# A change to a kernel

A Trainium2 kernel in Tile. Each change is traced through the code before it is run; then its result is given, and at the end why.

## The inputs

From the reference program:

~~~python
D_MODEL = 1024
BATCH = 1
SEQ = 256
DEPTH = 2
GRID_W = 64
CTX_LEN = 256
NA_HEAD_DIM = 64
NA_HEADS = (D_MODEL // 2) // NA_HEAD_DIM
NA_W = NA_HEADS * NA_HEAD_DIM
NA_WIN_R = 8
NA_WIN_C = 16
GDN_HEAD_DIM = 128
GDN_HEADS = (D_MODEL - NA_W) // GDN_HEAD_DIM
GDN_W = GDN_HEADS * GDN_HEAD_DIM
MIX_W = NA_W + GDN_W
GDN_CONV = 5
GDN_CHUNK = 64
ROPE_BASE = 10000.0
D_FF = 4 * D_MODEL
IN_COLS = 3 * NA_W + 4 * GDN_W + 4 * GDN_HEADS
N_MOD = 6
LN_EPS = 1e-5
NORM_EPS = 1e-6
DEEPNORM_ALPHA = (2 * DEPTH) ** 0.25
DEEPNORM_BETA = (8 * DEPTH) ** -0.25
kernel_name = 'hybrid_na_gdn_diffusion_block'
_drawn_inputs = setup_inputs
def setup_inputs(seed: int = 0) -> dict:
    key = jax.random.key(seed)
    ks = jax.random.split(key, 20)
    f32 = jnp.float32
    nrm = lambda k, s: jax.random.normal(k, s, f32)
    x = nrm(ks[0], (BATCH, SEQ, D_MODEL))
    c = nrm(ks[1], (BATCH, D_MODEL))
    ctx = nrm(ks[2], (BATCH, CTX_LEN, D_MODEL))
    c_ctx = nrm(ks[3], (D_MODEL,))
    w_ada = nrm(ks[4], (DEPTH, D_MODEL, N_MOD * D_MODEL)) * (0.5 * D_MODEL ** -0.5)
    b_ada = 0.02 * nrm(ks[5], (DEPTH, N_MOD * D_MODEL))
    w_in = nrm(ks[6], (DEPTH, D_MODEL, IN_COLS)) * D_MODEL ** -0.5
    conv_w = nrm(ks[7], (DEPTH, GDN_CONV, 3 * GDN_W)) * GDN_CONV ** -0.5
    a_log = jnp.log(jax.random.uniform(ks[8], (DEPTH, 2, GDN_HEADS), f32, minval=1.0, maxval=16.0))
    dt = jnp.exp(jax.random.uniform(ks[9], (DEPTH, 2, GDN_HEADS), f32,
                                    minval=math.log(1e-3), maxval=math.log(1e-1)))
    dt_bias = dt + jnp.log(-jnp.expm1(-dt))
    gdn_norm_w = 1.0 + 0.02 * nrm(ks[10], (DEPTH, GDN_HEAD_DIM))
    rpb = 0.02 * nrm(ks[11], (DEPTH, NA_HEADS, 2 * NA_WIN_R - 1, 2 * NA_WIN_C - 1))
    w_out = nrm(ks[12], (DEPTH, MIX_W, D_MODEL)) * (MIX_W ** -0.5 * DEEPNORM_BETA)
    ln1_g = 1.0 + 0.02 * nrm(ks[13], (DEPTH, D_MODEL))
    ln1_b = 0.02 * nrm(ks[14], (DEPTH, D_MODEL))
    w_mlp1 = nrm(ks[15], (DEPTH, D_MODEL, D_FF)) * D_MODEL ** -0.5
    w_mlp2 = nrm(ks[16], (DEPTH, D_FF, D_MODEL)) * (D_FF ** -0.5 * DEEPNORM_BETA)
    ln2_g = 1.0 + 0.02 * nrm(ks[17], (DEPTH, D_MODEL))
    ln2_b = 0.02 * nrm(ks[18], (DEPTH, D_MODEL))
    return {'x': x, 'c': c, 'ctx': ctx, 'c_ctx': c_ctx, 'w_ada': w_ada, 'b_ada': b_ada, 'w_in': w_in,
            'conv_w': conv_w, 'a_log': a_log, 'dt_bias': dt_bias, 'gdn_norm_w': gdn_norm_w, 'rpb': rpb,
            'w_out': w_out, 'ln1_g': ln1_g, 'ln1_b': ln1_b, 'w_mlp1': w_mlp1, 'w_mlp2': w_mlp2,
            'ln2_g': ln2_g, 'ln2_b': ln2_b}
def setup_inputs(seed=0):
    import zlib
    import numpy as np
    out = dict(_drawn_inputs(seed))
    spreads = {}
    factors = {'ctx': 3.495, 'b_ada': 3.369, 'a_log': 4.198, 'gdn_norm_w': 39.977, 'rpb': 200.0}
    for name, (base, spread) in spreads.items():
        noise = np.random.default_rng([zlib.crc32(name.encode()), seed]).standard_normal(out[name].shape)
        drawn = base * np.exp(spread * noise) if base else spread * noise
        out[name] = jnp.asarray(drawn.astype(out[name].dtype))
    for name, factor in factors.items():
        out[name] = (out[name] * factor).astype(out[name].dtype)
    return out
~~~

## The kernel

This version passes the check below. Parts that the changes do not touch are left out, as marked.

~~~python
import math
from contextlib import ExitStack
import numpy as np
import concourse.bass as bass
import concourse.bacc as _bacc
import concourse.tile as _tile
from concourse import mybir
from concourse.bass_utils import run_bass_kernel_spmd as _run
from concourse._compat import with_exitstack
F32 = mybir.dt.float32
F32R = mybir.dt.float32r
I32 = mybir.dt.int32
# ... lines 13 to 16 left out
L = 2
D = 1024
KT = 8
# ... lines 20 to 26 left out
C_ID, C_U, C_L, C_MA, C_MB, C_MC, C_CM, C_COS, C_SIN, C_END = 0, 128, 256, 384, 512, 640, 768, 832, 1088, 1344
# ... lines 28 to 55 left out
def layouts(x, c, ctx, c_ctx, w_ada, b_ada, w_in, conv_w, a_log, dt_bias, gdn_norm_w, rpb, w_out,
# ... lines 57 to 63 left out
    o["xtok"] = f(xt)
    o["xT"] = f(xt.T.reshape(8, 128, 512).transpose(1, 0, 2))
    o["cT"] = f(np.stack([c[0], c_ctx], -1).reshape(8, 128, 2).transpose(1, 0, 2))
    o["w_ada"] = w_ada
# ... lines 68 to 73 stand in the diff
    gq, gk, gv = (w_in[:, :, 1536 + 512 * i:1536 + 512 * (i + 1)] for i in range(3))
    z = w_in[:, :, 3072:3584]
    gd = np.stack([colblk(u, 4) for u in (gk, gq, gv)], 2)
    na = np.stack([colblk(u, 4) for u in (nk, nq)], 2)
    vz = np.stack([colblk(u, 4) for u in (nv, z)], 1)
# ... lines 79 to 85 stand in the diff
    cw = conv_w.reshape(L, 5, 3, 4, 128)[:, :, [1, 0, 2]]
    o["conv_w"] = f(cw.transpose(0, 4, 3, 2, 1)).reshape(L, 128, 60)
    o["ad"] = f(np.concatenate([a_log.reshape(L, 8), dt_bias.reshape(L, 8)], -1))
    o["gnw"] = gdn_norm_w.reshape(L, 128, 1)
    o["lnr"] = f(np.stack([ln1_g, ln1_b, ln2_g, ln2_b], 1))
    o["lnT"] = f(np.stack([ln1_g, ln1_b, ln2_g, ln2_b], 1).reshape(L, 4, 8, 128).transpose(0, 3, 1, 2)).reshape(L, 128, 32)
    rp = np.zeros((L, 8, 15, 127), np.float32)
    rp[..., 48:79] = rpb
# ... lines 94 to 100 stand in the diff
def body(ctx, tc, a, out, dump=None):
    nc = tc.nc
    V, S, G, PE, SP = nc.vector, nc.scalar, nc.gpsimd, nc.tensor, nc.sync
    dump = dump or (lambda name, ap: None)
    P0 = ctx.enter_context(tc.tile_pool(name="P0", bufs=1))
    PP = ctx.enter_context(tc.tile_pool(name="PP", bufs=1, space=PSUM))
    def acc(name):
        return PP.tile([128, 512], F32, name=name, tag="acc", bufs=2)
    def sm(name):
        return PP.tile([128, 512], F32, name=name, tag="g", bufs=3)
    def sn(name):
# ... lines 112 to 118 stand in the diff
    cm = cst[:, C_CM:C_CM + 64]
    cosT = cst[:, C_COS:C_COS + 256].rearrange("p (t d) -> p t d", t=2)
# ... lines 121 to 126 stand in the diff
        y, z = small(shape, "ry"), small(shape, "rz")
        i = small(shape, "ri", I32)
        V.tensor_scalar(i, x.bitcast(I32), 1, None, op0=ALU.logical_shift_right)
        V.tensor_scalar(y.bitcast(I32), i, -1.0, float(0x5F3759DF), op0=ALU.mult, op1=ALU.add)
        for k in range(3):
            V.tensor_tensor(z, y, y, op=ALU.mult)
            V.scalar_tensor_tensor(z, z, -0.5, x, op0=ALU.mult, op1=ALU.mult)
# ... lines 134 to 145 stand in the diff
    def mm3(o, l, r, start, stop):
        PE.matmul(o, l[0], r[0], start=start, stop=False)
        PE.matmul(o, l[0], r[1], start=False, stop=False)
        PE.matmul(o, l[1], r[0], start=False, stop=stop)
    def new_h(pool):
        return (pool.tile([128, KT, NTOK], F32R, name="hhi", tag="hhi"),
                pool.tile([128, KT, NTOK], F32R, name="hlo", tag="hlo"))
    cT = P0.tile([128, 8, 2], F32, name="cT")
    SP.dma_start(cT, a["cT"])
    ct = small([128, 8, 2], "ct")
    S.activation(ct, cT, AF.Tanh, scale=0.5)
    scT = P0.tile([128, 8, 32], F32, name="scT")
    V.memset(scT, 0.0)
# ... lines 159 to 169 stand in the diff
                PE.matmul(st["ps"][32 * g:32 * g + 32, :], scT[:, k, :], tiles[g // 2][:, 512 * (g % 2):512 * (g % 2) + 512],
                          start=(k == 0), stop=(k == 7), tile_position=(0, 32 * g))
# ... lines 172 to 182 stand in the diff
                mods[l] = P0.tile([128, 6, 2, 8], F32, name="mods", tag="mods", bufs=2)
            m = mods[l]
            pv = pt.rearrange("p j (a b s) -> p a b j s", a=2, b=2)
            for s in range(2):
                for i in range(2):
                    V.tensor_copy(m[:, 2 * gr + i, s, :].rearrange("p (b j) -> p b j", b=2), pv[:, i, :, :, s])
# ... lines 189 to 194 stand in the diff
        if l not in lnT:
            lnT[l] = P0.tile([128, 4, 8], F32, name="lnT", tag="lnT", bufs=2)
            SP.dma_start(lnT[l], a["lnT"][l].rearrange("p (a b) -> p a b", a=4))
        A = P0.tile([128, 2, 8], F32, name="mA", tag="mA", bufs=2)
        B = P0.tile([128, 2, 8], F32, name="mB", tag="mB", bufs=2)
        sh, sc = (0, 1) if which == 1 else (3, 4)
        V.tensor_scalar(A, m[:, sc], 1.0, None, op0=ALU.add)
        return A, B, m[:, sh]
    def fuse_cols(A, B, sh, l, ln):
        g = lnT[l][:, 2 * ln].unsqueeze(1).to_broadcast([128, 2, 8])
        b = lnT[l][:, 2 * ln + 1].unsqueeze(1).to_broadcast([128, 2, 8])
        V.tensor_tensor(B, A, b, op=ALU.mult)
        V.tensor_tensor(B, B, sh, op=ALU.add)
        V.tensor_tensor(A, A, g, op=ALU.mult)
    def seg(t):
        return 1 if t < 2 else 0
    def ln(MP, l, which, t, z, cols, h):
        st = small([128, 2, 6], "bst")
        for i in range(2):
            V.bn_stats(st[:, i], z[:, 512 * i:512 * i + 512])
        mv = small([128, 2], "bmv")
        V.bn_aggr(mv, st.rearrange("p a b -> p (a b)"))
        ve = small([128, 1], "ve")
        V.tensor_scalar(ve, mv[:, 1:2], LN_EPS, None, op0=ALU.add)
        rs = small([128, 1], "rs")
        rsq(rs, ve, [128, 1])
        nm = small([128, 1], "nm")
        V.scalar_tensor_tensor(nm, mv[:, 0:1], -1.0, rs, op0=ALU.mult, op1=ALU.mult)
        n = MP.tile([128, 1024], F32, name="lnn", tag="lnn", bufs=2)
        S.activation(n, z, AF.Identity, bias=nm, scale=rs)
        if h is not None:
            A, B = cols
            s = seg(t)
            for i in range(2):
                p = sn("lnp").rearrange("p (j c) -> p j c", j=4)
                for j in range(4):
                    PE.transpose(p[:, j], n[:, 512 * i + 128 * j:512 * i + 128 * j + 128], ident)
                hf = MP.tile([128, 4, 128], F32, name="lnh", tag="lnh", bufs=2)
                for j in range(4):
                    k = 4 * i + j
                    S.activation(hf[:, j], p[:, j], AF.Identity, bias=B[:, s, k:k + 1], scale=A[:, s, k:k + 1])
                dh = h[0][:, 4 * i:4 * i + 4, 128 * t:128 * t + 128]
                dl = h[1][:, 4 * i:4 * i + 4, 128 * t:128 * t + 128]
# ... lines 238 to 271 stand in the diff
        sb = [128, 4, 8]
        y, e, s, s2, po = (small(sb, "sp%d" % i, bufs=1) for i in range(5))
        bc = lambda ap: ap.unsqueeze(1).to_broadcast(sb)
        V.tensor_tensor(y, ptv[:, :, 8:16], bc(ad[:, 1]), op=ALU.add)
        V.scalar_tensor_tensor(e, y, -1.0, y, op0=ALU.mult, op1=ALU.max)
        S.activation(e, e, AF.Exp, scale=-1.0)
        V.tensor_scalar(s, e, 2.0, None, op0=ALU.add)
        V.reciprocal(s, s)
        V.tensor_tensor(s, s, e, op=ALU.mult)
        V.tensor_tensor(s2, s, s, op=ALU.mult)
# ... lines 282 to 285 left out
        V.tensor_tensor(po, po, s, op=ALU.mult)
        V.scalar_tensor_tensor(po, y, 0.0, po, op0=ALU.max, op1=ALU.add)
# ... lines 288 to 310 left out
        kd = P0.tile(sb, F32, name="kd", tag="kd")
        V.tensor_tensor(kd, gt, gc, op=ALU.subtract)
        V.tensor_scalar(kd, kd, 0.0, None, op0=ALU.min)
        S.activation(kd, kd, AF.Exp)
# ... lines 315 to 320 stand in the diff
        def proj_T(w, t0, name):
            ps = acc(name)
            for k in range(KT):
                mm3(ps[:, t0:], (w[0][:, 128 * k:128 * k + 128], w[1][:, 128 * k:128 * k + 128]),
                    (hT[0][:, k, t0:], hT[1][:, k, t0:]), k == 0, k == KT - 1)
            return ps
        def gdn_conv(h, kind):
            b = 3 * h + kind
# ... lines 329 to 347 stand in the diff
            pt = sm("gtr").rearrange("p (t c) -> p t c", t=4)
            for t in range(q0, 4):
                PE.transpose(pt[:, t], ac[:, 128 * t:128 * t + 128], ident)
            return pt, q0
        def gdn_head(h):
            ss = small([128, 2, 4], "gss")
            rs = small([128, 2, 4], "grs")
            tk = {}
            if last:
# ... lines 357 to 369 stand in the diff
                G.tensor_tensor(x_, x_, cosT, op=ALU.mult)
                G.tensor_tensor(x_, x_, ra, op=ALU.add)
            V.tensor_scalar(ss, ss, 4 * NORM_EPS, None, op0=ALU.add)
            rsq(rs, ss, [128, 2, 4])
            V.tensor_scalar(rs[:, 1], rs[:, 1], 128.0 ** -0.5, None, op0=ALU.mult)
            for kind in (0, 1):
                q0 = 2 if last and kind else 0
                x_ = tk[kind][:, q0:]
                V.tensor_tensor(x_, x_, rs[:, kind, q0:].unsqueeze(2).to_broadcast([128, 4 - q0, 128]), op=ALU.mult)
                pb = sm("gtb").rearrange("p (t c) -> p t c", t=4)
                for t in range(q0, 4):
                    PE.transpose(pb[:, t], tk[kind][:, t], ident)
# ... lines 382 to 394 stand in the diff
            for h in range(H):
                PE.matmul(ps[:, h], g[:, t, 4 * d + h:4 * d + h + 1].to_broadcast([128, 128]), mU if d == 0 else mL,
                          start=True, stop=True)
            return ps
# ... lines 399 to 419 left out
        MT = M.tile([128, 32, 32], F32, name="MT", tag="o4", bufs=2)
        Y = M.tile([128, 32, 32], F32, name="Y", tag="o4", bufs=2)
        for b in range(4):
            V.transpose(MT[q4[b]], U[q4[b], :, q4[b]].rearrange("p n i -> p i n"))
# ... lines 424 to 430 stand in the diff
                            Y[:, j:j + 1, 0:j].to_broadcast([128, m, j]), op=ALU.mult)
            V.tensor_tensor(Y[:, j + 1:, 0:j], Y[:, j + 1:, 0:j], tv, op=ALU.subtract)
        for b in range(4):
            V.transpose(XT[q4[b], :, q4[b]].rearrange("p n i -> p i n"), Y.rearrange("p i j -> p j i")[q4[b]])
# ... lines 435 to 471 left out
        vn, on = {}, {}
        done = {t: 0 for t in ts}
        def scan_step(step, d):
# ... lines 475 to 487 left out
            pv = sm("pvn").rearrange("p (h c) -> p h c", h=4)
# ... lines 489 to 513 left out
        def o_stage(t):
# ... lines 515 to 517 left out
            at = []
# ... lines 519 to 541 left out
            sq = tr("osq").rearrange("p (h c) -> p h c", h=4)
# ... lines 543 to 549 left out
        def o_final(t):
            px = sm("pox").rearrange("p (h c) -> p h c", h=4)
            for h in range(H):
                PE.transpose(px[:, h], on[t][:, h], ident)
            of = tr("ofin").rearrange("p (h c) -> p h c", h=4)
            for i in range(2):
                V.tensor_tensor(of[:, 2 * i:2 * i + 2], px[:, 2 * i:2 * i + 2], gzt[i][:, :, 128 * t:128 * t + 128], op=ALU.mult)
            to_mix(of, 4, 4, t)
# ... lines 558 to 584 stand in the diff
            if 1:
                for t in to:
                    lat = t >= 2
                    nkt = 4 if lat else 2
                    po_ = sn("po")[:, :130].rearrange("p (a d) -> p a d", a=2)
                    for a2 in range(2):
                        hs = slice(64 * a2, 64 * a2 + 64)
                        hd = 2 * hp + a2
                        ps = sn("pss")
                        PE.matmul(ps[:, :128 * nkt], nqT[hp][hs, 128 * t:128 * t + 128], nkT[hp][hs, :128 * nkt],
                                  start=True, stop=True)
                        p_ = tr2("p_")
                        nm = small([128, 1], "anm")
# ... lines 598 to 604 stand in the diff
                                                   scalar=mx, op0=ALU.add, op1=ALU.max, accum_out=mx2)
                            V.tensor_scalar(nm, mx2, -1.0, None, op0=ALU.mult)
                            S.activation(p_[:, 256:], p_[:, 256:], AF.Exp, bias=nm)
                        else:
# ... lines 609 to 614 left out
                        V.tensor_copy(pT[:, :128 * nkt], pp[:, :128 * nkt])
                        for kt_ in range(nkt):
                            PE.matmul(po_[:, a2], pT[:, 128 * kt_:128 * kt_ + 128], nv[:, kt_, hd], start=kt_ == 0, stop=kt_ == nkt - 1)
                    rc = small([128, 2, 1], "arc")
# ... lines 619 to 632 stand in the diff
                ps = proj_T(w, t0, "psn")
                dstt = M.tile([128, NTOK], F32, name="nqk", tag="nqk", bufs=4)
                if kind:
                    S.activation(dstt[:, t0:], ps[:, t0:], AF.Copy, scale=0.125)
                    nqT[hp] = dstt
                else:
# ... lines 639 to 656 stand in the diff
            dl = mT[1][:, k0:k0 + nk_, 128 * t:128 * t + 128]
            S.activation(dh, p, AF.Copy)
# ... lines 659 to 665 stand in the diff
    def gate_rows(MP, l, which, segs):
        gr, g0 = (1, 0) if which == 1 else (2, 2)
        G_ = MP.tile([128, 2, 1024], F32, name="grow", tag="grow")
        for s in segs:
            for i in range(2):
                r = 32 * (g0 + i) + s
                p = sm("pgr")
                PE.matmul(p, ident[:, r:r + 1].to_broadcast([128, 128]), adr[l, gr], start=True, stop=True)
                S.activation(G_[:, s, 512 * i:512 * i + 512], p, AF.Copy)
        return G_
    def ln_rows(MP, l, which):
        r = MP.tile([128, 2, 1024], F32, name="lnrow", tag="lnrow")
        for i in range(2):
            SP.dma_start(r[:, i], a["lnr"][l, 2 * (which - 1) + i].rearrange("(o x) -> o x", o=1).to_broadcast([128, 1024]))
        return r
    def z_update(MP, x_, ps, G_, s, half, first):
        tmp = MP.tile([128, 512], F32, name="ztmp", tag="ztmp", bufs=2)
        cs = slice(512 * half, 512 * half + 512)
        V.tensor_tensor(tmp, ps, G_[:, s, cs], op=ALU.mult)
        if first:
# ... lines 686 to 802 stand in the diff
    a = {k: nc.dram_tensor(k, v.shape, F32, kind="ExternalInput").ap() for k, v in arrs.items()}
    o = nc.dram_tensor("out_0_dram", (256, 1024), F32, kind="ExternalOutput").ap()
    with _tile.TileContext(nc) as tc:
# ... lines 806 to 808 left out
~~~

## The check

Each version is built for the chip and then run in the instruction-level simulator with its race detector on. The run must end, and the outputs must be finite and agree with the reference within bounds. A version can fail by a data race, a semaphore race, a deadlock, NaN or inf, wrong values, a read of memory that it has not written, or a refusal by the build. The simulator fills memory that was never written with NaN and refuses most reads of bytes that still belong to an earlier tile. Tile gives a tile its slot at its first write; tiles of one tag take their slots in the order in which the code first writes them, while other ready work may be reordered; a deadlock over slots is found when the kernel is built. The race detector takes semaphore waits and drains, with what follows from them, as order. Queue order serves between TensorE's matmuls and transposes, except in the row-tile case below; on another engine it does not order a compute instruction's write after an earlier compute instruction's read, whatever the distance. It also counts as data races, when nothing orders them, two engines on one PSUM bank and 32-partition quadrant, reads included; two matmuls from different row tiles of one tiling mode into one bank and quadrant; and two Pool instructions in which different Q7 cores both read or both write the same 16 partitions, the cores being counted from each operand's start partition. A wait on an engine's compute instruction covers its earlier compute instructions. Most reads of SBUF or PSUM bytes last written under another tensor's name are refused, padding included.

## Change 1, to the kernel above

~~~diff
--- before.py
+++ after.py
@@ -68,6 +68,9 @@
     ba = np.zeros((L, 3, 4, 32, 512), np.float32)
     ba[:, :, :, 0] = ba[:, :, :, 1] = b_ada.reshape(L, 3, 4, 512)
     o["b_ada"] = ba.reshape(L, 3, 128, 512)
+    b0 = np.zeros((2, 4, 32, 512), np.float32)
+    b0[:, 0:2] = ba[0, 0].reshape(2, 2, 32, 512).transpose(1, 0, 2, 3)
+    o["b_ada0"] = b0.reshape(2, 128, 512)
     def colblk(w, n):
         return w.reshape(L, 8, 128, n, 128).transpose(0, 3, 2, 1, 4)
     nq, nk, nv = (w_in[:, :, 512 * i:512 * (i + 1)] for i in range(3))
@@ -79,7 +82,9 @@
     o["w_gdn"] = f(gd).reshape(L, 12, 128, 1024)
     o["w_na"] = f(na).reshape(L, 8, 128, 1024)
     o["w_vz"] = f(vz).reshape(L, 2, 4, 128, 1024)
-    o["w_ba"] = f(w_in[:, :, 3584:3600].reshape(L, 8, 128, 16).transpose(0, 2, 1, 3)).reshape(L, 128, 128)
+    wb = np.zeros((L, 128, 8, 32), np.float32)
+    wb[..., :16] = w_in[:, :, 3584:3600].reshape(L, 8, 128, 16).transpose(0, 2, 1, 3)
+    o["w_ba"] = wb.reshape(L, 128, 256)
     o["w_out"] = f(w_out.reshape(L, 4, 2, 128, 2, 512).transpose(0, 4, 1, 3, 2, 5)).reshape(L, 2, 4, 128, 1024)
     o["w1"] = f(colblk(w_mlp1, 32)).reshape(L, 32, 128, 1024)
     o["w2"] = f(w_mlp2.reshape(L, 16, 2, 128, 2, 512).transpose(0, 4, 1, 3, 2, 5)).reshape(L, 2, 16, 128, 1024)
@@ -94,7 +99,7 @@
     c64 = np.arange(64)
     rp = rp[..., c64[None, :] - c64[:, None] + 63]
     rp = np.stack([rp[:, :, 5 - j:11 - j] for j in range(2)], 1)
-    o["rpb"] = f(rp.reshape(L, 2, 2, 4, 6, 64, 64).transpose(0, 2, 1, 5, 3, 4, 6)).reshape(L, 2, 128, 24 * 64)
+    o["rpb"] = f(rp.reshape(L, 2, 4, 2, 6, 64, 64).transpose(0, 2, 1, 5, 3, 4, 6)).reshape(L, 4, 128, 12 * 64)
     o["const"] = constants()
     return o
 @with_exitstack
@@ -112,7 +117,6 @@
         return PP.tile([128, 512], F32, name=name, tag="n", bufs=3)
     P_dram = ctx.enter_context(tc.tile_pool(name="PD", bufs=1, space=bass.MemoryType.DRAM))
     cst = P0.tile([128, C_END], F32, name="cst")
-    SP.dma_start(cst, a["const"])
     ident = cst[:, C_ID:C_ID + 128]
     mU, mL = cst[:, C_U:C_U + 128], cst[:, C_L:C_L + 128]
     MA, MB, MC = (cst[:, o:o + 128] for o in (C_MA, C_MB, C_MC))
@@ -121,6 +125,11 @@
     sinT = cst[:, C_SIN:C_SIN + 256].rearrange("p (t d) -> p t d", t=2)
     ones = P0.tile([128, 128], F32, name="ones")
     V.memset(ones, 1.0)
+    sel = P0.tile([128, 16], F32, name="sel")
+    def late_const():
+        V.tensor_tensor(sel, ident[:, 0:16], ident[:, 32:48], op=ALU.add)
+        V.tensor_tensor(sel, sel, ident[:, 64:80], op=ALU.add)
+        V.tensor_tensor(sel, sel, ident[:, 96:112], op=ALU.add)
     def small(shape, name, dt=F32, bufs=3):
         return P0.tile(shape, dt, name=name, tag="sm_" + name, bufs=bufs)
     def rsq(outp, x, shape):
@@ -134,12 +143,13 @@
             V.scalar_tensor_tensor(outp if k == 2 else y, z, 1.5, y, op0=ALU.add, op1=ALU.mult)
     def wraw(src, name="wraw"):
         r = P0.tile([128, 1024], F32, name=name, tag="wraw", bufs=4)
-        SP.dma_start(r, src)
+        if src is not None:
+            SP.dma_start(r, src)
         return r
     def wload(src):
         r = wraw(src)
-        hi = P0.tile([128, 1024], F32R, name="whi", tag="whi", bufs=2)
-        lo = P0.tile([128, 1024], F32R, name="wlo", tag="wlo", bufs=2)
+        hi = P0.tile([128, 1024], F32R, name="whi", tag="whi", bufs=3)
+        lo = P0.tile([128, 1024], F32R, name="wlo", tag="wlo", bufs=3)
         S.activation(hi, r, AF.Copy)
         V.tensor_tensor(lo, r, hi.bitcast(F32), op=ALU.subtract)
         return hi, lo
@@ -159,11 +169,11 @@
     V.scalar_tensor_tensor(ct, ct, 1.0, cT, op0=ALU.add, op1=ALU.mult)
     V.tensor_scalar(scT[:, :, 0:2], ct, 0.5, None, op0=ALU.mult)
     mods, adr = {}, {}
-    def ada_steps(l, gr):
+    def ada_steps(l, gr, bank):
         st = {}
         def step(k):
             if k == 0:
-                st["ps"] = acc("adaps")
+                st["ps"] = bank("adaps")
             tiles = [wraw(a["w_ada"][l, 128 * k:128 * (k + 1), 2048 * gr + 1024 * i:2048 * gr + 1024 * (i + 1)])
                      for i in range(2)]
             for g in range(4):
@@ -172,11 +182,11 @@
             if k == 7:
                 finish()
         def finish():
-            b = P0.tile([128, 512], F32, name="bad", tag="wraw", bufs=4)
-            SP.dma_start(b, a["b_ada"][l, gr])
+            b = wraw(None)
+            SP.dma_start(b[:, :512], a["b_ada"][l, gr])
             r = P0.tile([128, 512], F32, name="adr", tag="adr%d" % (gr if gr else 1))
-            V.tensor_tensor(r, st["ps"], b, op=ALU.add)
-            pt = sm("adat").rearrange("p (j c) -> p j c", j=4)
+            V.tensor_tensor(r, st["ps"], b[:, :512], op=ALU.add)
+            pt = bank("adat").rearrange("p (j c) -> p j c", j=4)
             for j in range(4):
                 PE.transpose(pt[:, j], r[:, 128 * j:128 * j + 128], ident)
             if gr == 0:
@@ -189,6 +199,31 @@
             if gr:
                 adr[l, gr] = r
         return [lambda k=k: step(k) for k in range(8)]
+    def ada_first():
+        m = mods[0] = P0.tile([128, 6, 2, 8], F32, name="mods", tag="mods", bufs=2)
+        for i in range(2):
+            ps = acc("adaps")
+            for k in range(8):
+                r = wraw(None)
+                src = a["w_ada"][0, 128 * k:128 * (k + 1), 0:2048].rearrange("p (m c) -> p m c", m=2)
+                SP.dma_start(r.rearrange("p (m c) -> p m c", m=2), src[:, :, 512 * i:512 * i + 512])
+                for mm in range(2):
+                    g = 2 * (k % 2) + mm
+                    PE.matmul(ps[32 * g:32 * g + 32, :], scT[:, k, :], r[:, 512 * mm:512 * mm + 512],
+                              start=(k < 2), stop=(k >= 6), tile_position=(0, 32 * g))
+            if i == 0:
+                SP.dma_start(cst, a["const"])
+            b = P0.tile([128, 512], F32, name="bad0", tag="adr1")
+            SP.dma_start(b, a["b_ada0"][i])
+            V.tensor_tensor(b, ps, b, op=ALU.add)
+            pt = sn("adat").rearrange("p (j c) -> p j c", j=4)
+            for j in range(4):
+                PE.transpose(pt[:, j], b[:, 128 * j:128 * j + 128], ident)
+            pv = pt.rearrange("p j (q m s) -> p q m j s", q=2, m=2)
+            for s in range(2):
+                d = m[:, 0:2, s, 4 * i:4 * i + 4]
+                V.tensor_copy(d, pv[:, 0, :, :, s])
+                V.tensor_tensor(d, d, pv[:, 1, :, :, s], op=ALU.add)
     lnT = {}
     def mod_cols(l, which):
         m = mods[l]
@@ -238,34 +273,43 @@
                 S.activation(dh, hf, AF.Copy)
                 V.tensor_tensor(dl, hf, dh.bitcast(F32), op=ALU.subtract)
         return n
-    def mixer(l, hT):
+    def start_proj(l, hT, blocks, cols):
+        c0, c1 = cols
+        for b, st in blocks.items():
+            if "ps" not in st:
+                st["ps"] = acc("psg")
+                st["w"] = wload(a["w_gdn"][l, b])
+            w = st["w"]
+            for k in range(KT):
+                mm3(st["ps"][:, c0:c1], (w[0][:, 128 * k:128 * k + 128], w[1][:, 128 * k:128 * k + 128]),
+                    (hT[0][:, k, c0:c1], hT[1][:, k, c0:c1]), k == 0, k == KT - 1)
+    def mixer(l, hT, pre, ctx_m):
         last = l == L - 1
         ts = range(4)
         to = range(2, 4) if last else range(4)
-        M = ctx_m.enter_context(tc.tile_pool(name="mix%d" % l, bufs=1))
+        M = ctx_m.enter_context(tc.tile_pool(name="mix%d" % l, bufs=1, reuse_waits="tile"))
         def tr(name, shape=(128, 512), dt=F32, bufs=None):
-            return M.tile(list(shape), dt, name=name, tag="tr", bufs=8)
+            return M.tile(list(shape), dt, name=name, tag="tr", bufs=6)
         cw = P0.tile([128, 12, 5], F32, name="cw", tag="cw")
         SP.dma_start(cw, a["conv_w"][l].rearrange("p (b k) -> p b k", b=12))
         ad = P0.tile([128, 2, 8], F32, name="ad", tag="ad")
         SP.dma_start(ad, a["ad"][l].rearrange("(o x) -> o x", o=1).to_broadcast([128, 16]).rearrange("p (a b) -> p a b", a=2))
         gnw = P0.tile([128, 1], F32, name="gnw", tag="gnw")
         SP.dma_start(gnw, a["gnw"][l])
-        wba = P0.tile([128, 128], F32, name="wba", tag="wba")
-        SP.dma_start(wba, a["w_ba"][l])
-        wbh = P0.tile([128, 8, 16], F32R, name="wbh", tag="wbh")
-        wbl = P0.tile([128, 8, 16], F32R, name="wbl", tag="wbl")
-        S.activation(wbh.rearrange("p a b -> p (a b)"), wba, AF.Copy)
-        V.tensor_tensor(wbl.rearrange("p a b -> p (a b)"), wba, wbh.rearrange("p a b -> p (a b)").bitcast(F32), op=ALU.subtract)
-        ps = acc("psba")
+        wba = P0.tile([128, 8, 32], F32, name="wba", tag="wba")
+        SP.dma_start(wba.rearrange("p a b -> p (a b)"), a["w_ba"][l])
+        ps = sn("psba")
         for k in range(KT):
-            mm3(ps[:16], (wbh[:, k], wbl[:, k]), (hT[0][:, k], hT[1][:, k]), k == 0, k == KT - 1)
+            g = k % 4
+            for i in range(2):
+                PE.matmul(ps[32 * g:32 * g + 32, :], wba[:, k], hT[i].bitcast(F32)[:, k], start=(k < 4 and i == 0),
+                          stop=(k >= 4 and i == 1), tile_position=(0, 32 * g))
         ba = tr("ba")
-        S.activation(ba[:16], ps[:16], AF.Copy)
+        S.activation(ba, ps, AF.Copy)
         pt = sm("bat")
         ptv = pt[:, :64].rearrange("p (t c) -> p t c", t=4)
         for t in ts:
-            PE.transpose(ptv[:, t], ba[:16, 128 * t:128 * t + 128], ident[:16, :16])
+            PE.matmul(ptv[:, t], ba[:, 128 * t:128 * t + 128], sel, start=True, stop=True)
         beta = P0.tile([128, 4, 8], F32, name="beta", tag="beta")
         S.activation(beta, ptv[:, :, 0:8], AF.Tanh, scale=0.5)
         V.tensor_scalar(beta, beta, 0.5, 0.5, op0=ALU.mult, op1=ALU.add)
@@ -315,6 +359,17 @@
         V.tensor_tensor(kd[:, :, 0:4], kd[:, :, 0:4], beta[:, :, 0:4], op=ALU.mult)
         if l == 0:
             dump("beta", beta), dump("g", g), dump("gc", gc)
+        U = M.tile([128, 32, 128], F32, name="U", tag="U")
+        XT = M.tile([128, 32, 128], F32, name="XT", tag="XT")
+        cnt = [0, 0]
+        cins = U.rearrange("p a b -> p (a b)")[:, :3640].rearrange("p (i s c) -> p i s c", i=7, s=2)
+        for i in range(7):
+            G.memset(cins[:, i, :, 0:2], 0.0)
+            G.memset(cins[:, i, :, 258:260], 0.0)
+        def ar(name):
+            cnt[0] += 1
+            i = cnt[0] % 8
+            return XT[:, 4 * i:4 * i + 4].rearrange("p a b -> p (a b)")
         kqT = [M.tile([128, 2, NTOK], F32, name="kqT%d" % h, tag="kqT%d" % h) for h in range(H)]
         ktok = [M.tile([128, 4, 128], F32, name="ktok%d" % h, tag="ktok%d" % h) for h in range(H)]
         vtok = [M.tile([128, 4, 128], F32, name="vtok%d" % h, tag="vtok%d" % h) for h in range(H)]
@@ -329,19 +384,20 @@
             lat_only = last and kind == 1
             t0 = 256 if lat_only else 0
             sg = 1 if lat_only else 0
-            w = wload(a["w_gdn"][l, b])
-            ps = proj_T(w, t0, "psg")
+            if b in pre:
+                ps = pre[b]["ps"]
+            else:
+                ps = proj_T(wload(a["w_gdn"][l, b]), t0, "psg")
             psv = ps.rearrange("p (s c) -> p s c", s=2)
-            cin = M.tile([128, 2, 260], F32, name="cin", tag="tr", bufs=8)
-            G.memset(cin[:, :, 0:2], 0.0)
-            G.memset(cin[:, :, 258:260], 0.0)
+            cnt[1] += 1
+            cin = cins[:, cnt[1] % 7]
             S.activation(cin[:, sg:, 2:258], psv[:, sg:], AF.Copy)
-            ac = tr("cacc")
+            ac = ar("cacc")
             av = ac.rearrange("p (s c) -> p s c", s=2)[:, sg:]
             S.activation(av, psv[:, sg:], AF.Copy, scale=cw[:, b, 2:3])
             for kk in (0, 1, 3, 4):
                 V.scalar_tensor_tensor(av, cin[:, sg:, kk:kk + 256], cw[:, b, kk:kk + 1], av, op0=ALU.mult, op1=ALU.add)
-            th = tr("cth")
+            th = ar("cth")
             S.activation(th[:, t0:], ac[:, t0:], AF.Tanh, scale=0.5)
             V.scalar_tensor_tensor(ac[:, t0:], th[:, t0:], 1.0, ac[:, t0:], op0=ALU.add, op1=ALU.mult)
             q0 = 2 if lat_only else 0
@@ -357,13 +413,13 @@
                 V.memset(ss, 1.0)
             for kind in (0, 1):
                 pt, q0 = gdn_conv(h, kind)
-                tk[kind] = ktok[h] if kind == 0 else tr("qtok").rearrange("p (t c) -> p t c", t=4)
+                tk[kind] = ktok[h] if kind == 0 else ar("qtok").rearrange("p (t c) -> p t c", t=4)
                 S.activation(tk[kind][:, q0:], pt[:, q0:], AF.Copy)
-                sq = tr("gsq").rearrange("p (t c) -> p t c", t=4)
+                sq = ar("gsq").rearrange("p (t c) -> p t c", t=4)
                 S.activation(sq[:, q0:], pt[:, q0:], AF.Square)
                 V.tensor_reduce(ss[:, kind, q0:], sq[:, q0:], axis=AX.X, op=ALU.add)
                 x_ = tk[kind][:, 2:4]
-                ra = tr("rope")[:, :256].rearrange("p (t c) -> p t c", t=2)
+                ra = ar("rope")[:, :256].rearrange("p (t c) -> p t c", t=2)
                 hv = lambda ap, i: ap.rearrange("p t (a s c) -> p (t a) s c", a=2, s=2)[:, :, i]
                 for i in range(2):
                     G.tensor_tensor(hv(ra, i), hv(x_, 1 - i), hv(sinT, i), op=ALU.mult)
@@ -382,13 +438,25 @@
                 S.activation(kqT[h][:, kind].rearrange("p (t c) -> p t c", t=4)[:, q0:], pb[:, q0:], AF.Copy)
             pt, _ = gdn_conv(h, 2)
             S.activation(vtok[h], pt, AF.Copy, scale=0.5)
+        def tr2(name):
+            return M.tile([128, 512], F32, name=name, tag="tr2", bufs=3)
+        nv = M.tile([128, 4, 8, 65], F32, name="nv", tag="nv")
+        G.memset(nv[:, :, :, 64:65], 1.0)
+        def proj_nv(hp):
+            w = wload(a["w_vz"][l, 0, hp])
+            ps = proj_T(w, 0, "psv")
+            vT = tr2("vT")
+            S.activation(vT, ps, AF.Copy)
+            pv_ = sn("pvt")
+            for t in ts:
+                PE.transpose(pv_[:, 128 * t:128 * t + 128], vT[:, 128 * t:128 * t + 128], ident)
+            S.activation(nv[:, :, 2 * hp:2 * hp + 2, 0:64], pv_.rearrange("p (t a d) -> p t a d", t=4, a=2), AF.Copy)
         for h in range(H):
             gdn_head(h)
+            proj_nv(h)
         if l == 0:
             for h in range(H):
                 dump("kT%d" % h, kqT[h]), dump("v%d" % h, vtok[h]), dump("kt%d" % h, ktok[h])
-        U = M.tile([128, 32, 128], F32, name="U", tag="U")
-        XT = M.tile([128, 32, 128], F32, name="XT", tag="XT")
         G.memset(XT, 0.0)
         def gcrow(t, d):
             ps = sm("gcr").rearrange("p (h c) -> p h c", h=4)
@@ -424,7 +492,7 @@
         S.activation(Y, MT, AF.Copy, scale=-1.0)
         V.memset(Y.rearrange("p a b -> p (a b)")[:, 0:1024:33], 1.0)
         for j in range(1, 31):
-            tm = M.tile([128, 256], F32, name="btmp", tag="tr", bufs=8)
+            tm = M.tile([128, 256], F32, name="btmp", tag="tr", bufs=6)
             m = 31 - j
             tv = tm[:, :m * j].rearrange("p (a b) -> p a b", a=m)
             V.tensor_tensor(tv, MT[:, j + 1:, j:j + 1].to_broadcast([128, m, j]),
@@ -558,27 +626,11 @@
         for step in range(4):
             for d in range(2):
                 scan_step(step, d)
-        def tr2(name):
-            return M.tile([128, 512], F32, name=name, tag="tr2", bufs=3)
-        for stp in extra:
-            stp()
-        del extra[:]
-        nv = M.tile([128, 4, 8, 65], F32, name="nv", tag="nv")
-        G.memset(nv[:, :, :, 64:65], 1.0)
         nqT, nkT = {}, {}
-        for hp in range(4):
-            w = wload(a["w_vz"][l, 0, hp])
-            ps = proj_T(w, 0, "psv")
-            vT = tr2("vT")
-            S.activation(vT, ps, AF.Copy)
-            pv_ = sn("pvt")
-            for t in ts:
-                PE.transpose(pv_[:, 128 * t:128 * t + 128], vT[:, 128 * t:128 * t + 128], ident)
-            S.activation(nv[:, :, 2 * hp:2 * hp + 2, 0:64], pv_.rearrange("p (t a d) -> p t a d", t=4, a=2), AF.Copy)
-        def load_bias(hh):
-            bias = M.tile([128, 24, 64], F32, name="bias", tag="bias")
-            SP.dma_start(bias, a["rpb"][l, hh].rearrange("p (e c) -> p e c", e=24))
-            G.tensor_tensor(bias, bias, cm.unsqueeze(1).to_broadcast([128, 24, 64]), op=ALU.add)
+        def load_bias(hp):
+            bias = M.tile([128, 12, 64], F32, name="bias", tag="bias")
+            SP.dma_start(bias, a["rpb"][l, hp].rearrange("p (e c) -> p e c", e=12))
+            G.tensor_tensor(bias, bias, cm.unsqueeze(1).to_broadcast([128, 12, 64]), op=ALU.add)
             return bias
         obs = {}
         def attend(hp, bias):
@@ -598,7 +650,7 @@
                         if lat:
                             mx, mx2 = small([128, 1], "amx"), small([128, 1], "amx2")
                             V.tensor_reduce(mx, ps[:, 0:256], axis=AX.X, op=ALU.max)
-                            e0 = 6 * (hd % 4) + 2 - 2 * (t - 2)
+                            e0 = 6 * a2 + 2 - 2 * (t - 2)
                             bia = bias[:, e0:e0 + 4, :]
                             V.tensor_tensor_reduce(out=p_[:, 256:].rearrange("p (e c) -> p e c", e=4),
                                                    in0=ps[:, 256:].rearrange("p (e c) -> p e c", e=4), in1=bia, scale=1.0,
@@ -619,14 +671,16 @@
                     V.reciprocal(rc, po_[:, :, 64:65])
                     ob = obs[hp, t] = M.tile([128, 2, 64], F32, name="ob", tag="ob", bufs=16)
                     V.tensor_tensor(ob, po_[:, :, 0:64], rc.to_broadcast([128, 2, 64]), op=ALU.mult)
-        def att_final(t):
-            px = sn("pxo").rearrange("p (h c) -> p h c", h=4)
-            for hp in range(4):
-                PE.transpose(px[:, hp], obs[hp, t].rearrange("p a d -> p (a d)"), ident)
-            to_mix(px, 0, 4, t)
-        for hp in range(4):
-            if hp % 2 == 0:
-                bias = load_bias(hp // 2)
+        def att_final(hp):
+            px = sn("pxo")
+            for t in to:
+                PE.transpose(px[:, 128 * t:128 * t + 128], obs[hp, t].rearrange("p a d -> p (a d)"), ident)
+            dh, dl = mT[0][:, hp, c_o:], mT[1][:, hp, c_o:]
+            S.activation(dh, px[:, c_o:], AF.Copy)
+            V.tensor_tensor(dl, px[:, c_o:], dh.bitcast(F32), op=ALU.subtract)
+        c_o = 256 if last else 0
+        def pair(hp):
+            bias = load_bias(hp)
             for kind in (0, 1):
                 w = wload(a["w_na"][l, 2 * hp + kind])
                 t0 = 256 if (last and kind) else 0
@@ -639,18 +693,23 @@
                     V.tensor_copy(dstt, ps)
                     nkT[hp] = dstt
             attend(hp, bias)
-        gz, gzt = {}, {}
+        gzt = {}
+        def proj_z(h):
+            if h % 2 == 0:
+                gzt[h // 2] = M.tile([128, 2, 512], F32, name="gz", tag="o4", bufs=2)
+            w = wload(a["w_vz"][l, 1, h])
+            ps = proj_T(w, c_o, "psz")
+            th = tr("zth")
+            S.activation(th[:, c_o:], ps[:, c_o:], AF.Tanh, scale=0.5)
+            gz = gzt[h // 2][:, h % 2]
+            V.scalar_tensor_tensor(gz[:, c_o:], th[:, c_o:], 1.0, ps[:, c_o:], op0=ALU.add, op1=ALU.mult)
+            G.tensor_scalar(gz[:, c_o:], gz[:, c_o:], gnw, 0.5, op0=ALU.mult, op1=ALU.mult)
+        pair(0)
+        pair(1)
         for h in range(H):
-            if h % 2 == 0:
-                gzt[h // 2] = gz["t"] = M.tile([128, 2, 512], F32, name="gz", tag="o4", bufs=2)
-            w = wload(a["w_vz"][l, 1, h])
-            t0 = 256 if last else 0
-            ps = proj_T(w, t0, "psz")
-            th = tr("zth")
-            S.activation(th[:, t0:], ps[:, t0:], AF.Tanh, scale=0.5)
-            gz[h] = gz["t"][:, h % 2]
-            V.scalar_tensor_tensor(gz[h][:, t0:], th[:, t0:], 1.0, ps[:, t0:], op0=ALU.add, op1=ALU.mult)
-            G.tensor_scalar(gz[h][:, t0:], gz[h][:, t0:], gnw, 0.5, op0=ALU.mult, op1=ALU.mult)
+            proj_z(h)
+        pair(2)
+        pair(3)
         mT = new_h(P0)
         def to_mix(p, k0, nk_, t):
             dh = mT[0][:, k0:k0 + nk_, 128 * t:128 * t + 128]
@@ -659,7 +718,11 @@
             V.tensor_tensor(dl, p, dh.bitcast(F32), op=ALU.subtract)
         for t in to:
             o_final(t)
-            att_final(t)
+        for hp in range(4):
+            att_final(hp)
+        for gr in (1, 2):
+            for stp in ada_steps(l, gr, sm):
+                stp()
         if l == 0:
             dump("mT", mT[0].bitcast(F32)), dump("mTl", mT[1].bitcast(F32))
         return mT
@@ -686,117 +749,140 @@
             V.scalar_tensor_tensor(x_[:, cs], x_[:, cs], ALPHA, tmp, op0=ALU.mult, op1=ALU.add)
         else:
             V.tensor_tensor(x_[:, cs], x_[:, cs], tmp, op=ALU.add)
-    def tok_mm(srcs, half, kmap, tt, sink, alt):
+    def tok_mm(src, half, order, kmap, tt, sink, alt):
         pss = {}
         for i, t in enumerate(tt):
             two = (i >= 2) if len(tt) == 4 else half
             pss[t] = alt("pst2") if two else acc("pst2")
-        n = len(srcs)
-        for kp in range(n):
-            w = wload(srcs[kp])
+        n = len(order)
+        for i, kp in enumerate(order):
+            w = wload(src(half, kp))
             for k2 in range(2):
-                k = 2 * kp + k2
                 for t in tt:
                     ws = slice(512 * k2, 512 * k2 + 512)
-                    mm3(pss[t], kmap(k, t), (w[0][:, ws], w[1][:, ws]), k == 0, k == 2 * n - 1)
+                    mm3(pss[t], kmap(2 * kp + k2, t), (w[0][:, ws], w[1][:, ws]), i + k2 == 0, i == n - 1 and k2 == 1)
         for t in tt:
-            sink(t, pss[t])
-    extra = []
-    for stp in ada_steps(0, 0):
-        stp()
-    with ExitStack() as ctx_m:
-        hT = new_h(P0)
-        A, B, sh = mod_cols(0, 1)
-        with tc.tile_pool(name="xin", bufs=1) as XP:
-            for k in range(KT):
-                xk = XP.tile([128, 512], F32, name="xk", tag="xk", bufs=4)
-                SP.dma_start(xk, a["xT"][:, k])
-                for s in range(2):
-                    cs = slice(256, 512) if s == 0 else slice(0, 256)
-                    V.tensor_scalar(xk[:, cs], xk[:, cs], A[:, s, k:k + 1], sh[:, s, k:k + 1], op0=ALU.mult, op1=ALU.add)
-                S.activation(hT[0][:, k], xk, AF.Copy)
-                V.tensor_tensor(hT[1][:, k], xk, hT[0][:, k].bitcast(F32), op=ALU.subtract)
-        dump("h0", hT[0].bitcast(F32))
-        for gr in (1, 2):
-            extra += ada_steps(0, gr)
-        mT = mixer(0, hT)
+            sink(t, half, pss[t])
+    ada_first()
+    late_const()
+    hT = new_h(P0)
+    A, B, sh = mod_cols(0, 1)
+    with tc.tile_pool(name="xin", bufs=1) as XP:
+        for k in range(KT):
+            xk = XP.tile([128, 512], F32, name="xk", tag="xk", bufs=8)
+            SP.dma_start(xk, a["xT"][:, k])
+            for s in range(2):
+                cs = slice(256, 512) if s == 0 else slice(0, 256)
+                V.tensor_scalar(xk[:, cs], xk[:, cs], A[:, s, k:k + 1], sh[:, s, k:k + 1], op0=ALU.mult, op1=ALU.add)
+            S.activation(hT[0][:, k], xk, AF.Copy)
+            V.tensor_tensor(hT[1][:, k], xk, hT[0][:, k].bitcast(F32), op=ALU.subtract)
+    dump("h0", hT[0].bitcast(F32))
+    pre = {}
     x1d = P_dram.tile([256, 1024], F32, name="x1d")
     for l in range(L):
+        with ExitStack() as ctx_m:
+            mT = mixer(l, hT, pre, ctx_m)
         last = l == L - 1
         to = range(2, 4) if last else range(4)
+        groups = ([2], [3]) if last else ([0, 1], [2, 3])
         segs = (0,) if last else (0, 1)
-        hTn = None
-        with tc.tile_pool(name="mlp%d" % l, bufs=1) as MP:
+        t0 = 256 if last else 0
+        width = 512 - t0
+        nb, nq_ = 8, 4
+        with tc.tile_pool(name="mlp%d" % l, bufs=1, reuse_waits="tile") as MP:
             xr = {}
             for t in to:
                 xr[t] = MP.tile([128, 1024], F32, name="x%d" % t, tag="x%d" % t)
                 SP.dma_start(xr[t], a["xtok"][128 * t:128 * t + 128] if l == 0 else x1d[128 * (t - 2):128 * (t - 1)])
-            G_ = gate_rows(MP, l, 1, segs)
-            for half in range(2):
-                tok_mm([a["w_out"][l, half, kp] for kp in range(4)], half,
-                       lambda k, t: (mT[0][:, k, 128 * t:128 * t + 128], mT[1][:, k, 128 * t:128 * t + 128]), to,
-                       lambda t, ps: z_update(MP, xr[t], ps, G_, 1 if t < 2 else 0, half, True), sm)
+            G1 = gate_rows(MP, l, 1, segs)
+            rows = ln_rows(MP, l, 1)
             A, B, sh = mod_cols(l, 2)
             fuse_cols(A, B, sh, l, 0)
             h2 = new_h(MP)
-            rows = ln_rows(MP, l, 1)
-            for t in to:
+            def ln1(t):
                 n = ln(MP, l, 1, t, xr[t], (A, B), h2)
                 G.tensor_tensor(xr[t], n, rows[:, 0], op=ALU.mult)
                 G.tensor_tensor(xr[t], xr[t], rows[:, 1], op=ALU.add)
+            at = {}
+            def mlp1(b, key, c0, c1):
+                w = wload(a["w1"][l, b])
+                ps = sm("pm1")
+                for k in range(KT):
+                    mm3(ps[:, c0:c1], (w[0][:, 128 * k:128 * k + 128], w[1][:, 128 * k:128 * k + 128]),
+                        (h2[0][:, k, c0:c1], h2[1][:, k, c0:c1]), k == 0, k == KT - 1)
+                if key not in at:
+                    at[key] = (MP.tile([128, width], F32R, name="ah", tag="ah", bufs=nb),
+                               MP.tile([128, width], F32R, name="al", tag="al", bufs=nb))
+                r = MP.tile([128, 512], F32, name="mr", tag="mr", bufs=3)
+                S.activation(r[:, c0:c1], ps[:, c0:c1], AF.Relu)
+                V.tensor_tensor(r[:, c0:c1], r[:, c0:c1], r[:, c0:c1], op=ALU.mult)
+                ah, al = (x[:, c0 - t0:c1 - t0] for x in at[key])
+                S.activation(ah, r[:, c0:c1], AF.Copy)
+                V.tensor_tensor(al, r[:, c0:c1], ah.bitcast(F32), op=ALU.subtract)
+            def zu1(t, half, ps):
+                z_update(MP, xr[t], ps, G1, 1 if t < 2 else 0, half, True)
+            def mk(k, t):
+                return mT[0][:, k, 128 * t:128 * t + 128], mT[1][:, k, 128 * t:128 * t + 128]
+            npre = 0 if last else 4
+            for gi, grp in enumerate(groups):
+                for half in range(2):
+                    tok_mm(lambda h_, kp: a["w_out"][l, h_, kp], half, (2, 3, 0, 1), mk, grp, zu1, sm)
+                if gi == 1:
+                    for b in range(npre):
+                        mlp1(b, b, 0, 256)
+                for t in grp:
+                    ln1(t)
+            for b in range(npre):
+                mlp1(b, b, 256, 512)
             if l == 0:
                 dump("x1_2", xr[2]), dump("h2", h2[0].bitcast(F32))
-            G_ = gate_rows(MP, l, 2, segs)
-            if not last:
-                for gr in range(3):
-                    extra += ada_steps(l + 1, gr)
-            t0 = 256 if last else 0
-            nq_ = 2 if last else 4
-            nb = 32 // nq_
-            nstep = 0
+            G2 = gate_rows(MP, l, 2, segs)
+            extra = [] if last else ada_steps(l + 1, 0, acc)
+            rows2 = ln_rows(MP, l, 2)
+            def ln2(t):
+                n = ln(MP, l, 2, t, xr[t], None if last else (A2, B2), hTn)
+                if last:
+                    for i in range(2):
+                        cs = slice(512 * i, 512 * i + 512)
+                        V.tensor_tensor(xr[t][:, cs], n[:, cs], rows2[:, 0, cs], op=ALU.mult)
+                        V.tensor_tensor(xr[t][:, cs], xr[t][:, cs], rows2[:, 1, cs], op=ALU.add)
+                        SP.dma_start(out[128 * (t - 2):128 * (t - 1), cs], xr[t][:, cs])
+                elif t >= 2:
+                    G.tensor_tensor(xr[t], n, rows2[:, 0], op=ALU.mult)
+                    G.tensor_tensor(xr[t], xr[t], rows2[:, 1], op=ALU.add)
+                    SP.dma_start(x1d[128 * (t - 2):128 * (t - 1)], xr[t])
             for qd in range(nq_):
-                at = {}
-                for b in range(nb):
-                    w = wload(a["w1"][l, nb * qd + b])
-                    ps = sm("pm1")
-                    for k in range(KT):
-                        mm3(ps[:, t0:], (w[0][:, 128 * k:128 * k + 128], w[1][:, 128 * k:128 * k + 128]),
-                            (h2[0][:, k, t0:], h2[1][:, k, t0:]), k == 0, k == KT - 1)
-                    r = MP.tile([128, 512], F32, name="mr", tag="mr", bufs=3)
-                    S.activation(r[:, t0:], ps[:, t0:], AF.Relu)
-                    V.tensor_tensor(r[:, t0:], r[:, t0:], r[:, t0:], op=ALU.mult)
-                    w_ = 512 - t0
-                    ah = MP.tile([128, w_], F32R, name="ah", tag="ah", bufs=nb)
-                    al = MP.tile([128, w_], F32R, name="al", tag="al", bufs=nb)
-                    S.activation(ah, r[:, t0:], AF.Copy)
-                    V.tensor_tensor(al, r[:, t0:], ah.bitcast(F32), op=ALU.subtract)
-                    at[b] = (ah, al)
+                for b in range(npre if qd == 0 else 0, nb):
+                    mlp1(nb * qd + b, (qd, b) if qd else b, t0, 512)
                     if extra:
                         extra.pop(0)()
                 def kmap(k, t):
                     o = 128 * t - t0
-                    return at[k][0][:, o:o + 128], at[k][1][:, o:o + 128]
-                for half in range(2):
-                    tok_mm([a["w2"][l, half, nb // 2 * qd + kp] for kp in range(nb // 2)], half, kmap, to,
-                           lambda t, ps: z_update(MP, xr[t], ps, G_, 1 if t < 2 else 0, half, qd == 0), sn)
-            for stp in extra:
-                stp()
-            del extra[:]
-            rows = ln_rows(MP, l, 2)
-            if not last:
-                A, B, sh = mod_cols(l + 1, 1)
-                fuse_cols(A, B, sh, l, 1)
-                hTn = new_h(P0)
-            for t in to:
-                n = ln(MP, l, 2, t, xr[t], None if last else (A, B), hTn)
-                if last or t >= 2:
-                    G.tensor_tensor(xr[t], n, rows[:, 0], op=ALU.mult)
-                    G.tensor_tensor(xr[t], xr[t], rows[:, 1], op=ALU.add)
-                    SP.dma_start(out[128 * (t - 2):128 * (t - 1)] if last else x1d[128 * (t - 2):128 * (t - 1)], xr[t])
-        if not last:
-            dump("h1", hTn[0].bitcast(F32))
-            with ExitStack() as ctx_m:
-                mT = mixer(l + 1, hTn)
+                    x = at[(qd, k) if qd else k]
+                    return x[0][:, o:o + 128], x[1][:, o:o + 128]
+                def zu2(t, half, ps):
+                    z_update(MP, xr[t], ps, G2, 1 if t < 2 else 0, half, qd == 0)
+                src = lambda h_, kp: a["w2"][l, h_, nb // 2 * qd + kp]
+                if qd < nq_ - 1:
+                    for half in range(2):
+                        tok_mm(src, half, range(nb // 2), kmap, to, zu2, sn)
+                else:
+                    hTn = None
+                    if not last:
+                        A2, B2, sh = mod_cols(l + 1, 1)
+                        fuse_cols(A2, B2, sh, l, 1)
+                        hTn = new_h(P0)
+                    pre = {} if last else {0: {}, 2: {}}
+                    for gi, grp in enumerate(groups):
+                        for half in range(2):
+                            tok_mm(src, half, range(nb // 2), kmap, grp, zu2, sn)
+                        if gi == 1 and not last:
+                            start_proj(l + 1, hTn, pre, (0, 256))
+                        for t in grp:
+                            ln2(t)
+                    if not last:
+                        start_proj(l + 1, hTn, pre, (256, 512))
+        hT = hTn
 def kernel(**inputs):
     arrs = layouts(**inputs)
     nc = _bacc.Bacc("TRN2", target_bir_lowering=False, num_devices=1)
~~~

### Trace

1. The diff, hunk by hunk.
 - Layouts: adds `b_ada0` (2,128,512), pads `w_ba` to (L,128,256), regroups `rpb` to (L,4,128,768).
 - `cst` is loaded later, inside `ada_first`; a new `sel` [128,16] is built by `late_const`.
 - `wraw(None)` is allowed; `whi` and `wlo` go from 2 to 3 slots.
 - `ada_steps` gains `bank`; its bias lives in a `wraw` slot.
 - `ada_first`: PSUM `acc` and `sn`, tag `adr1`, `mods`.
 - `start_proj`: `acc` banks kept for the next mixer; `mixer` takes `pre` and `ctx_m`.
 - Mixer: `psba` moves to `sn` with four column tiles; `U` and `XT` are allocated early as scratch (`cins`, `ar`); `tr` goes from 8 to 6 slots; `nv` and `tr2` move earlier.
 - Attention: bias per pair, `att_final` per head pair, ada groups 1 and 2 after it in `sm` banks.
 - MLP: `tok_mm` takes a `src` function and an order; token groups; `mlp1` in halves; `extra = ada_steps(l + 1, 0, acc)` popped from the `mlp1` loop.

2. `ada_first` accumulation. g = 2*(k%2)+mm. k=0 writes g=0,1 with start; k=1 writes g=2,3 with start; k=2..5 accumulate; k=6 and 7 stop. `first_mm` clears a bank × quadrant per the Trainium skill's PSUM page, so the four quadrants are independent. All use row position 0, so only column tiles differ. Closed by `start=(k < 2), stop=(k >= 6)`.

3. Its bias and columns. `ba[0, 0]` has 512-column group 2m+i; `reshape(2, 2, 32, 512).transpose(1, 0, 2, 3)` gives [i, m], put in quadrants 0 and 1, with zeros in 2 and 3. PSUM quadrant 2q+mm matches `(q m s)`. `d` is [128,2,4], as is `pv[:, 0, :, :, s]`. Each vector instruction has one PSUM input. `ident` is first read by the transposes, after `SP.dma_start(cst, a["const"])` at i=0. Values agree.

4. `sel` and beta. `sel[p,c]` is 1 where p%32 == c, for c below 16. `psba` gets k=0..3 with start on i=0, and k=4..7 stop on i=1; quadrant g sums k=g and g+4. Padding columns 16..31 of each quadrant are zero weights, so every row of `ba` is written. `PE.matmul(ptv[:, t], ba[...], sel)` sums four quadrants into [128,16]. The groups are single matmuls, so clearing bits at the next `start` loses nothing.

5. Scratch in `U` and `XT`. Seven `cins` slots of 520 take 3640 of 4096 elements; halos are zeroed once, and convolutions write only 2:258. `ar` uses eight 512-element slices of `XT`. Does `qtok` survive the ring? For a head, calls after it are gsq, rope, then cacc and cth of kind 2: four more before reuse at eight. Its last read is the transpose before kind 2. Closed. `G.memset(XT, 0.0)` follows under the same tile name, so it is tracked.

6. `rpb`: reshape (L,2,4,2,6,64,64), transpose to (L, hp, j, row, a2, 6, col), 12*64 columns. `e0 = 6 * a2 + 2 - 2 * (t - 2)` is 2 or 0 for a2=0, and 8 or 6 for a2=1; e0+4 is at most 12. Closed.

7. Attention outputs. `obs` has 16 slots, for 4 pairs by at most 4 tiles, so none needs an early release. `att_final` fills `px[:, c_o:]`, exactly what is read. Ada groups 1 and 2 run whole in `sm` banks with no other `sm` user between: at most two of three `g` slots. Closed.

8. `start_proj` banks. Blocks 0 and 2 hold both `acc` slots. Between them and `gdn_conv(0, 0)` only `ln2` and `psba` want banks, and they use `sn`. Block 1 then takes the slot block 0 releases. It keeps two `whi` tiles of three, with no `wload` until both halves are done. The second `start` on columns 256:512 clears bits only of finished columns. Closed.

9. `w_out` in groups. With two tiles `two = half`: half 0 takes two `acc`, half 1 two `sn`; `mlp1` takes `sm`. No ada bank is open here. Closed.

10. Now the MLP with `extra`, at l=0. `extra = ada_steps(l + 1, 0, acc)` has 8 steps. Step 0 does `st["ps"] = bank("adaps")`, an `acc` slot, and step 7 calls `finish()`, which has its last read. Pops are one per `mlp1` in `range(npre if qd == 0 else 0, nb)`, with `npre` 4 and `nb` 8. Thus qd=0 runs b=4,5,6,7 and pops steps 0..3 only. Before the change, 8 pops in each of quarters 0 to 2 closed each group before `tok_mm`.

11. Next in qd=0: `tok_mm(src, half, range(nb // 2), kmap, to, zu2, sn)` with `to` = 0..3. `two = (i >= 2) if len(tt) == 4` gives `acc` for t=0 and t=1, `sn` for t=2 and t=3. `acc` has `bufs=2`: adaps holds one, t=0 takes the other, t=1 has none. Can either slot be freed?

12. By t=0? Its sum needs w2 blocks kp=0..3. `whi` has 3 slots: kp=0,1,2 fill them. Each block is also read by t=1, which cannot begin, so none of the three is released. kp=3's `S.activation(hi, r, AF.Copy)` waits for a slot, and t=0 cannot finish. Even if ready work overtakes t=1, this stays.

13. By adaps? Its remaining steps 4..7 are in qd=1, b=0..3, and need `wraw` tiles. Tag order of `wraw` after the `mlp1` blocks: half 0 kp=0..3, half 1 kp=0..3, w1 block 8, then ada step 4. kp=0..2 of half 0 release; kp=3 is held because its `hi` is blocked; half 1 kp=0,1,2 take the other three of `bufs=4`. Half 1 kp=3 gets none, so step 4's loads can never be written. Both exits close on themselves, with no timing involved.

14. Remaining places. In `mlp1`, `ah` and `al` have 8 slots and qd=0 has 8 keys. `adr1` reused by `ada_steps(1, 0)` follows the read in `gate_rows(MP, 0, 1, ...)`. Layer 1 has `extra = []`, so it lacks the cycle. The P0 and mixer space totals cannot be formed from the printed lines.

15. Weighing: the only fault found is the cycle of adaps, pst2 for t=1, `whi` and `wraw` in qd=0 of layer 0. It is certain on every schedule, and a slot deadlock is found when the kernel is built, before any value is computed. A space refusal remains a small unresolved alternative. The forecast is a deadlock over slots.

Verdict before the run: it deadlocks (chance of passing: 4 in 100).

### Result

The version deadlocked.

~~~text
DeadlockException: Deadlock detected!
Tile gss_7738 (needed by I-7740, InstMemset from kernel.py::413) is waiting for a slot of tag 'sm_gss' of pool 'P0' (bufs=3); all of that tag's slots are held by gss_7155, gss_7308, gss_7523.
Tile pst2_4614 (needed by I-4626, InstMatmult from kernel.py::157) is waiting for a slot of tag 'acc' of pool 'PP' (bufs=2); all of that tag's slots are held by adaps_4466, pst2_4613.
Tile whi_4709 (needed by I-4711, InstActivation from kernel.py::153) is waiting for a slot of tag 'whi' (without tag= or offset=, a tile's tag is its name) of pool 'P0' (bufs=3); all of that tag's slots are held by whi_4619, whi_4649, whi_4679.
Tile wraw_4843 (needed by I-4844, InstDMACopy from kernel.py::147) is waiting for a slot of tag 'wraw' (without tag= or offset=, a tile's tag is its name) of pool 'P0' (bufs=4); all of that tag's slots are held by wraw_4707, wraw_4753, wraw_4783, wraw_4813.
If the tiles on a line above must be live at the same time, raise bufs= for their tag or give some of them another tag.
  line 891, in kernel: with _tile.TileContext(nc) as tc:
~~~

## Trying a fix

Steps 10 to 13 found it: `adaps_4466` and `pst2_4613` hold `acc`, starving `pst2_4614`, with `whi_4709` and `wraw_4843` behind. A repair must close `adaps` before a `tok_mm`; popping from `qd` 1 fits all eight steps into eight blocks. `gss_7738` merely waits downstream.

~~~diff
--- before.py
+++ after.py
@@ -855,5 +855,5 @@
                 for b in range(npre if qd == 0 else 0, nb):
                     mlp1(nb * qd + b, (qd, b) if qd else b, t0, 512)
-                    if extra:
+                    if extra and qd:
                         extra.pop(0)()
                 def kmap(k, t):
~~~

In qd=0 both `acc` slots serve `pst2`. In qd=1 the eight pops, `finish()` included, precede `tok_mm`, so `adaps` and `adat` release their banks without needing a later sum. `mods[1]` is ready before `mod_cols(l + 1, 1)` in qd=3. No slot count rises. The remaining risk is a hidden fault: SBUF is tight with P0 and the MLP pool together, and layer 1 had not been scheduled fully. That leaves passing likely. Chance of passing: 79 in 100.

The patched version passed the check.

The run confirms that no cycle over slots is left and that the SBUF space suffices; the patched version was not run on a chip. The patch cures the fault and gives up only the overlap of the ada steps with quarter 0. "A repair must close `adaps` before a `tok_mm`" is too narrow: passing `sm` instead of `acc` to `ada_steps(l + 1, 0, acc)` would likely also break the cycle, untested.

## Why change 1 failed

The rule comes from the message and from how Tile orders the first writes of one tag: a slot frees only after its tile's last access, so a bank left open across a consumer that needs both slots at once needs a closing step that does not depend on that consumer. Before the change, the eight pops in each of quarters 0 to 2 of layer 0 ran a whole group, `finish()` included, before that quarter's `tok_mm`.

On a chip. The build stops while the instructions are being ordered, so no program exists and nothing reaches a chip.

The trace in hindsight. The forecast was right. Steps 10 to 13 decided it and hold.

Step 8 is false in "only `ln2` and `psba` want banks, and they use `sn`": `pt = sm("bat")` also takes a bank there, from tag `g`. Step 9 is false in "half 1 two `sn`": that call passes `sm` as `alt`, so half 1 takes two of the three `g` slots. Neither touches `acc`.

The patched version's pass settles the space doubt of steps 14 and 15, since the patch changes no tile. It also backs the closed steps on `ada_first`, `sel`, the scratch ring and the bias regrouping.

To carry over. When work with a PSUM bank open across calls is interleaved into a loop, count its steps up to the next consumer of that tag. If the bank is still open there, see whether the consumer can finish in the slots that remain; if it cannot, follow the other tags that the closing step needs to see whether it can still run.
